# A change to a kernel

A Trainium2 kernel in raw Bass. Each change is traced through the code before it is run; then its result is given, and at the end why.

## The inputs

From the reference program:

~~~python
D_MODEL = 1024
BATCH = 1
SEQ = 2048
DEPTH = 1
CHUNK = 64
HEAD_DIM = 64
ROPE_THETA = 10000.0
EPS = 1e-6
NEG = -1e30
MIX_W = D_MODEL
SWA_WIDTH = MIX_W // 2
SWA_Q_HEADS = SWA_WIDTH // HEAD_DIM
SWA_KV_HEADS = 2
SWA_GROUP = SWA_Q_HEADS // SWA_KV_HEADS
SWA_WINDOW = 128
SWA_WIN_CHUNKS = SWA_WINDOW // CHUNK
DIFF_WIDTH = MIX_W - SWA_WIDTH
DIFF_V_DIM = 2 * HEAD_DIM
DIFF_HEADS = DIFF_WIDTH // DIFF_V_DIM
Q_BLOCK = 128
D_FF = -(-8 * D_MODEL // (3 * 256)) * 256
IN_WIDTHS = [SWA_Q_HEADS * HEAD_DIM, SWA_KV_HEADS * HEAD_DIM, SWA_KV_HEADS * HEAD_DIM,
             DIFF_HEADS * 2 * HEAD_DIM, DIFF_HEADS * 2 * HEAD_DIM, DIFF_HEADS * DIFF_V_DIM]
IN_W = sum(IN_WIDTHS)
IN_SPLITS = [int(v) for v in np.cumsum(IN_WIDTHS)[:-1]]
kernel_name = "hybrid_swa_sink_diff_attn_block"
_drawn_inputs = setup_inputs
def setup_inputs(seed: int = 0) -> dict:
    key = jax.random.key(seed)
    ks = jax.random.split(key, 16)
    nrm = lambda k, shape, scale: jax.random.normal(k, shape, dtype=jnp.float32) * scale
    gain = lambda k, shape: 1.0 + 0.02 * jax.random.normal(k, shape, dtype=jnp.float32)
    return {
        "x": nrm(ks[0], (BATCH, SEQ, D_MODEL), 1.0),
        "w_in": nrm(ks[1], (DEPTH, D_MODEL, IN_W), D_MODEL ** -0.5),
        "swa_sinks": nrm(ks[2], (DEPTH, SWA_Q_HEADS), 1.0),
        "diff_lambda_q1": nrm(ks[3], (DEPTH, HEAD_DIM), 0.1),
        "diff_lambda_k1": nrm(ks[4], (DEPTH, HEAD_DIM), 0.1),
        "diff_lambda_q2": nrm(ks[5], (DEPTH, HEAD_DIM), 0.1),
        "diff_lambda_k2": nrm(ks[6], (DEPTH, HEAD_DIM), 0.1),
        "diff_subln": gain(ks[7], (DEPTH, DIFF_V_DIM)),
        "w_out": nrm(ks[8], (DEPTH, MIX_W, D_MODEL), MIX_W ** -0.5),
        "norm_mix_pre": gain(ks[9], (DEPTH, D_MODEL)),
        "norm_mix_post": gain(ks[10], (DEPTH, D_MODEL)),
        "norm_ffn_pre": gain(ks[11], (DEPTH, D_MODEL)),
        "norm_ffn_post": gain(ks[12], (DEPTH, D_MODEL)),
        "w_gate": nrm(ks[13], (DEPTH, D_MODEL, D_FF), D_MODEL ** -0.5),
        "w_up": nrm(ks[14], (DEPTH, D_MODEL, D_FF), D_MODEL ** -0.5),
        "w_down": nrm(ks[15], (DEPTH, D_FF, D_MODEL), D_FF ** -0.5),
    }
def setup_inputs(seed=0):
    import zlib
    import numpy as np
    out = dict(_drawn_inputs(seed))
    spreads = {}
    factors = {'swa_sinks': 8.0,
     'diff_lambda_q2': 8.0,
     'diff_subln': 3.296,
     'norm_mix_post': 3.53,
     'norm_ffn_pre': 3.402,
     'norm_ffn_post': 5.009}
    for name, (base, spread) in spreads.items():
        noise = np.random.default_rng([zlib.crc32(name.encode()), seed]).standard_normal(out[name].shape)
        drawn = base * np.exp(spread * noise) if base else spread * noise
        out[name] = __import__('jax').numpy.asarray(drawn.astype(out[name].dtype))
    for name, factor in factors.items():
        out[name] = (out[name] * factor).astype(out[name].dtype)
    return out
~~~

## The kernel

This version passes the check below. Parts that the changes do not touch are left out, as marked.

~~~python
from collections import namedtuple
from contextlib import ExitStack
import numpy as np
import concourse.bass as bass
from concourse import mybir
F32 = mybir.dt.float32
F32R = mybir.dt.float32r
BF16 = mybir.dt.bfloat16
ALU = mybir.AluOpType
ACT = mybir.ActivationFunctionType
AX = mybir.AxisListType
P = 128
S = 2048
D = 1024
TILES = S // P
KC = D // P
# ... lines 17 to 44 left out
class Banks:
    def __init__(self, banks, keys):
        self.keys = keys
        self.place = {key: n for n, key in enumerate(keys)}
# ... lines 49 to 60 left out
        self.before = {}
# ... lines 62 to 117 left out
Ends = namedtuple("Ends", "store_q turn_q hi_q lo_q ident half consts_made swa_stored v_stored stored parts split")
def proj_phase(nc, m, ps, x, w_in, g_pre, sinks, rope, swa_t, q_s, k_s, v_s):
# ... lines 120 to 152 left out
    xb = m.sb("x", [P, 2, D])
    junk = m.sb("junk", [P, D], BF16)
# ... lines 155 to 200 left out
    stored = [m.sem(f"stored{n}") for n in range(2)]
    dv_copied, masked = m.sem("dv_copied"), m.sem("masked")
    d_projected, d_parts, d_roped, d_turned, d_hi_done, d_split, d_stored = (
        {kind: m.sem(f"d{kind}_{what}") for kind in "qk"}
        for what in ("projected", "parts", "roped", "turned", "hi_done", "split", "stored"))
# ... lines 206 to 250 left out
    def sync(sp, prefetch):
# ... lines 252 to 263 left out
        def load_pieces(first, end):
            for n in range(first, end):
                _, c, at, width = pieces[n]
                if n >= RAW:
                    sp.wait_ge(w_lo_done, n - RAW + 1)
                sp.dma_start(w_raw[:, n % RAW, 0:width], w_view[c, :, at:at + width]).then_inc(w_loaded[n % RAW], 16)
        def store_swa(t):
            sp.wait_ge(o_added, 2 * SG * (t + 1))
            sp.dma_start(swa_t[:, :, t * P:(t + 1) * P], o_sum[:, t % 2, :, :]).then_inc(stored[t % 2], 16)
# ... lines 273 to 283 left out
        load_pieces(0, 4)
        load_x(1)
        load_rope(0)
        load_pieces(4, 2 * KC)
        load_x(2)
        load_rope(1)
        load_pieces(2 * KC, 3 * KC)
        for i in range(PASS):
# ... lines 292 to 298 left out
            if i == 1:
                load_pieces(3 * KC, 4 * KC)
            if attending(i - 1):
                store_v(i - 1)
            if i == TILES - 1:
                load_pieces(4 * KC, 5 * KC)
# ... lines 305 to 310 left out
    def gpsimd(pool):
# ... lines 312 to 314 left out
        def rstd_of(n):
# ... lines 316 to 319 left out
            pool_rstd(pool, rstd[:, q:q + 1], ss[:, q:q + 1], D, half[:, :], pool_step, n + 1).then_inc(rstd_ready, 1)
# ... lines 321 to 513 left out
    def vector(dve, beside):
# ... lines 515 to 526 left out
        def weights_lo(first, end):
            for n in range(first, end):
                region, c, _, width = pieces[n]
                dve.wait_ge(w_hi_done, n + 1)
                dve.scalar_tensor_tensor(w_lo[region][:, c, 0:width], w_raw[:, n % RAW, 0:width], g_col[:, c:c + 1],
                                         w_hi[region][:, c, 0:width].bitcast(F32), ALU.mult, ALU.subtract)\
                    .then_inc(w_lo_done, 1)
# ... lines 534 to 614 left out
        def add_o(t):
            q = t % 2
            for g in range(SG):
                dve.wait_ge(o_copied, SG * t + g + 1)
                if t >= 2 and g == 0:
                    dve.wait_ge(stored[q], 16 * (t // 2))
# ... lines 621 to 626 left out
        weights_lo(0, 2)
        turned_lo(0)
        scale_x(1)
        weights_lo(2, 2 * KC)
        for i in range(PASS):
# ... lines 632 to 643 left out
            if i == 1:
                weights_lo(2 * KC, 3 * KC)
# ... lines 646 to 651 left out
            if i == TILES - 1:
                weights_lo(3 * KC, 4 * KC)
            if i == TILES:
                weights_lo(FIRST["dq"] + BY_POOL, 5 * KC)
# ... lines 656 to 671 left out
    def tensor(pe):
# ... lines 673 to 683 left out
        def project(n, kind, k, region, width, done):
            q = n % 2
            b = free(kind, k)
            for c in range(KC):
# ... lines 688 to 693 left out
                for j, (lhs, rhs) in enumerate(((xt_hi, w_hi), (xt_hi, w_lo), (xt_lo, w_hi))):
# ... lines 695 to 707 left out
        def score(t):
# ... lines 709 to 711 left out
            for j in range(4):
                b = free("s", t, j)
                for h in range(2):
                    for n, stack in enumerate((q_hl, q_lh)):
# ... lines 716 to 728 left out
        def attend(t):
            pe.wait_ge(v_split, t + 1)
            slots = (0,) if t == 0 else (0, 1)
            for g in range(SG):
                b = free("o", t, g)
                for slot in slots:
                    pe.wait_ge(at_lo_done, 4 * t + 2 * g + slot + 1)
                    for n, a in enumerate((at_hi, at_lo)):
# ... lines 737 to 784 left out
    return (Phase(sync, gpsimd, scalar, vector, tensor),
            Ends(last_store, last_turn, last_hi, last_lo, ident, half, consts_made, stored, dv_stored, d_stored, d_parts, d_split))
S_SLOTS, T_SLOTS, A_SLOTS, Q_SLOTS = 5, 2, 4, 4
KINDS = {
# ... lines 789 to 792 left out
    "C": ("DVE", (-2.79,)),
# ... lines 794 to 805 left out
def attention_plan():
    tiles_in_turn = list(range(1, TILES, 2)) + list(range(TILES - 2, -1, -2))
    chunks = [-(-(t + 1) // 4) for t in tiles_in_turn]
# ... lines 809 to 817 left out
    for h in range(DH):
        for s in range(steps):
            n = chunks[s]
            part = [min(4, tiles_in_turn[s] + 1 - 4 * c) / 4 for c in range(n)]
# ... lines 822 to 830 left out
            add("C", h, s, us=0.46, after=[("E", h, s, m, c) for m in range(2) for c in range(n)])
            for c in range(n):
                combine = COMBINED_BY[c]
                add(combine, h, s, c, after=[("C", h, s)],
# ... lines 835 to 849 left out
        for kind, (engine, shifts) in KINDS.items():
# ... lines 851 to 865 left out
    return tiles_in_turn, chunks, order
def diff_attn(nc, m_, ps, ends, q_s, k_s, v_s, lambdas, mixed):
    tiles_in_turn, chunks, order = attention_plan()
    steps = len(tiles_in_turn)
# ... lines 870 to 874 left out
    def width(s, c):
        return min(4, tiles_in_turn[s] + 1 - 4 * c) * P
# ... lines 877 to 880 left out
    q_hl = m_.sb("q_hl", [P, Q_SLOTS, 2, P], F32R)
    q_lh = m_.sb("q_lh", [P, Q_SLOTS, 2, P], F32R)
    probs = m_.sb("probs", [P, 2, 2, S])
    at = m_.sb("at", [P, A_SLOTS, 4, P])
    ident, half = ends.ident, ends.half
# ... lines 886 to 903 left out
    q_loaded = [m_.sem(f"q_loaded{n}") for n in range(Q_SLOTS)]
# ... lines 905 to 912 left out
    stored = [m_.sem(f"stored{n}") for n in range(2)]
# ... lines 914 to 924 left out
        kind = COPIED_BY[c]
# ... lines 926 to 932 left out
        at = slice(4 * P * c, 4 * P * (c + 1))
        sp.dma_start(keys[h][:, :, at].bitcast(F32), k_s[:, h, :, at])\
            .then_inc(keys_loaded[c], 16)
    def load_values(sp, h, c):
        at = slice(4 * c, 4 * (c + 1))
        sp.dma_start(values[h][:, at, :], v_s[:, h, at, :]).then_inc(values_loaded[c], 16)
    def load_q(sp, h, s):
        slot, t = s % Q_SLOTS, tiles_in_turn[s]
        src = q_s[t, :, h, :, :]
        sp.dma_start(q_hl[:, slot, :, :].bitcast(F32), src).then_inc(q_loaded[slot], 16)
        sp.dma_start(q_lh[0:HD, slot, :, :].bitcast(F32), src[HD:P, :, :]).then_inc(q_loaded[slot], 16)
        sp.dma_start(q_lh[HD:P, slot, :, :].bitcast(F32), src[0:HD, :, :]).then_inc(q_loaded[slot], 16)
    def store(sp, h, s):
        row = tiles_in_turn[s] * P
        wait_apart(sp, met, (normed, h * steps + s + 1))
        sp.dma_start(mixed[row:row + P, h * VD:(h + 1) * VD], o_norm[:, s % 2, :]).then_inc(stored[s % 2], 16)
    def head(sp, h, first, last, beside):
        for s in range(steps):
            if s + Q_SLOTS < steps or not last:
                wait_apart(sp, met, (scored, h * total["S"] + ordinal["S", s, 1, chunks[s] - 1]))
                if first and tiles_in_turn[s + Q_SLOTS if s + Q_SLOTS < steps else 0] == TILES - 1:
                    sp.wait_ge(ends.stored["q"], 16 * TILES)
                if s + Q_SLOTS < steps:
                    load_q(sp, h, s + Q_SLOTS)
                else:
                    load_q(sp, h + 1, s + Q_SLOTS - steps)
            if first and s == 1:
                ends.store_q(sp)
            if first and s == 2:
                sp.wait_ge(ends.stored["k"], 16 * TILES)
                load_keys(sp, 0, 3)
            if s >= STORE_LAG:
                store(sp, h, s - STORE_LAG)
            elif not first:
                store(sp, h - 1, steps + s - STORE_LAG)
            if not last and s % 2 == 1:
                c = s // 4
                if s % 4 == 1:
                    wait_apart(sp, met, (keys_loaded[c], 16 * h + 16))
                    load_keys(sp, h + 1, c)
                else:
                    wait_apart(sp, met, (values_loaded[c], 16 * h + 16))
# ... lines 975 to 995 stand in the diff
            head(sp, h, False, False, beside)
        head(sp, DH - 1, False, True, beside)
        for s in range(steps - STORE_LAG, steps):
            store(sp, DH - 1, s)
            beside(sp, DH - 1, s + STORE_LAG)
    def lam_on_vector(dve, u):
        if u == 6:
            dve.wait_ge(lam_loaded, 64)
            dve.tensor_tensor(lam_prod[:, 0, :], lam_in[:, 0, :], lam_in[:, 1, :], ALU.mult).then_inc(lam_step, 1)
            dve.tensor_tensor(lam_prod[:, 1, :], lam_in[:, 2, :], lam_in[:, 3, :], ALU.mult).then_inc(lam_step, 1)
            dve.wait_ge(lam_step, 2)
            dve.tensor_reduce(lam_dot[:, :], lam_prod[:, :, :], AX.X, ALU.add).then_inc(lam_step, 1)
        if u == 10:
            dve.wait_ge(lam_step, 4)
            dve.scalar_tensor_tensor(neg_lam[:, :], lam_dot[:, 1:2], LAMBDA_INIT, lam_dot[:, 0:1],
                                     ALU.subtract, ALU.subtract).then_inc(lam_step, 1)
    def lam_on_scalar(act, u):
        if u == 8:
            act.wait_ge(lam_step, 3)
            act.activation(lam_dot[:, :], lam_dot[:, :], ACT.Exp).then_inc(lam_step, 1)
    def gpsimd(pool, beside):
        met = (ends.consts_made, 3)
        def perform(h, what, s, *rest):
# ... lines 1019 to 1030 left out
            elif what == "N":
# ... lines 1032 to 1036 left out
                if s >= 2 or not isinstance(h, int) or h > 0:
                    waits.append((stored[q], 16 * (h * (steps // 2) + s // 2)))
# ... lines 1039 to 1070 left out
    def vector(dve, beside):
        dve.wait_ge(lam_step, 5)
        def perform(h, what, s, *rest):
# ... lines 1074 to 1094 left out
            elif what == "C":
# ... lines 1096 to 1105 left out
            elif what == "B":
                c, = rest
                cols = slice(4 * P * c, 4 * P * c + width(s, c))
                if c == COMBINED_BY.index("B"):
# ... lines 1110 to 1128 left out
    def tensor(pe, beside):
        def perform(h, what, s, *rest):
            if what == "S":
                m, c = rest
                n, w = ordinal["S", s, m, c] - 1, width(s, c)
                if m == 0 and c == 0:
                    slot_uses = steps // Q_SLOTS
                    pe.wait_ge(q_loaded[s % Q_SLOTS], 48 * (h * slot_uses + s // Q_SLOTS + 1))
                if m == 0 and s == chunks.index(c + 1):
                    pe.wait_ge(keys_loaded[c], 16 * h + 16)
                slot_left(pe, exp_done, h, "S", n + 1 - len(S_BANKS))
                if h == 0 and n == S_SLOTS - 1:
                    pe.wait_ge(ends.parts["k"], TILES)
                b = S_BANKS[n % len(S_BANKS)]
                for j, stack in enumerate((q_hl, q_lh)):
                    last = pe.matmul(ps[:, b, 0:w], stack[:, s % Q_SLOTS, m, :],
# ... lines 1145 to 1147 left out
            elif what == "T":
# ... lines 1149 to 1152 left out
                if h == 0 and n < len(T_BANKS):
                    pe.wait_ge(ends.parts["q"], TILES)
# ... lines 1155 to 1159 left out
            elif what == "V":
# ... lines 1161 to 1163 left out
                if s == chunks.index(c + 1):
# ... lines 1165 to 1167 left out
                elif c == 0:
                    pe.wait_ge(ends.split["q"], TILES)
                for j in range(width(s, c) // P):
                    last = pe.matmul(ps[:, O_BANK, 0:VD], at[:, n % A_SLOTS, j, :],
                                     values[h][:, 4 * c + j, :],
                                     start=(c == 0 and j == 0), stop=(4 * c + j == tiles_in_turn[s]))
                last.then_inc(attended, 1)
        heads(pe, perform, "PE", beside)
    def mixed_stored(eng, tile):
        for q in range(2):
            n = DH * steps // 2
            if tile is not None:
                s = tiles_in_turn.index(tile)
                n = (DH - 1) * steps // 2 + s // 2 + 1 if s % 2 == q else 0
            if n:
                eng.wait_ge(stored[q], 16 * n)
    def all_scores_read(pe):
        pe.wait_ge(exp_done, DH * total["S"])
    return (Phase(sync, gpsimd, scalar, vector, tensor),
            HeadsEnd(prefetch, lam_on_scalar, lam_on_vector, mixed_stored, all_scores_read, chunks))
class TailMap:
    def __init__(self, nc, ident, half):
# ... lines 1190 to 1201 stand in the diff
        self.s1 = at("ff_s1", [P, 2, HT], 65536)
        self.a_hi = at("ff_a_hi", [P, 7, HT], 69632, F32R)
        self.a_lo = at("ff_a_lo", [P, 7, HT], 90112, F32R)
        self.s = [at(f"ff_s{n}", [P, HT], off) for n, off in enumerate((104448, 106496, 108544, 157696))]
        self.go = at("ff_go", [P, 7, HT], 143360)
        self.post_row = at("ff_post_row", [P, D], 83968)
        self.junk = at("ff_junk", [P, D], 88064, BF16)
        self.half = at("ff_half", [P, 4], 211968)
        self.ss = at("ff_ss", [P, 2, 4], 212000)
        self.rstd = at("ff_rstd", [P, 4], 212032)
        self.op_w_raw = at("op_w_raw", [P, 8, HT], 32768)
        self.op_x = at("op_x", [P, 2, D], 49152)
        self.op_y_norm = at("op_y_norm", [P, 2, D], 57344)
        self.op_w_hi = [at(f"op_w_hi{n}", [P, KC, HT], off, F32R) for n, off in enumerate((73728, 110592))]
        self.op_w_lo = [at(f"op_w_lo{n}", [P, KC, HT], off, F32R) for n, off in enumerate((94208, 126976))]
        self.op_mt_hi = at("op_mt_hi", [P, 2, KC, P], 143360, F32R)
# ... lines 1218 to 1224 stand in the diff
        self.op_even = [at(f"op_even{n}", [P, 2, 4, P], off) for n, off in enumerate((188416, 192512))]
        self.op_odd = at("op_odd", [P, 6, 4, P], 196608)
        self.op_junk = at("op_junk", [P, D], 208896, BF16)
        self.op_ident, self.op_half = ident, half
        self.op_sub_col = at("op_sub_col", [P, 1], 211488)
        self.op_y_ss = at("op_y_ss", [P, 2, 2], 211520)
        self.op_y_rstd = at("op_y_rstd", [P, 2], 211552)
        self.op_x_ss = at("op_x_ss", [P, 2], 211584)
        self.op_x_rstd = at("op_x_rstd", [P, 2], 211616)
class OutProj:
    SC = QA // P
    RAW = 8
    T1, T2, T3, T4, B22, B12 = range(6)
    B11, B21 = range(2)
    def __init__(self, nc, m, ps, b, heads, x, swa_t, mixed, w_out, subln, g_post, g_ffn, x_mid, hop_s):
        self.last_chunk = [n - 1 for n in heads.chunks]
        self.mixed_stored, self.heads_scored, self.last_step = heads.mixed_stored, heads.all_scores_read, TILES - 1
        self.nc, self.ps, self.b = nc, ps, b
        self.x, self.swa_t, self.mixed, self.w_out, self.subln = x, swa_t, mixed, w_out, subln
        self.g_post, self.g_ffn, self.x_mid, self.hop_s = g_post, g_ffn, x_mid, hop_s
# ... lines 1245 to 1261 left out
        self.y_squared, self.y_normed, self.pool_step = m.sem("y_squared"), m.sem("y_normed"), m.sem("pool_step")
        self.y_rstd_ready, self.x_added, self.x_squared = m.sem("y_rstd_ready"), m.sem("x_added"), m.sem("x_squared")
        self.x_rstd_ready, self.h_ready, self.h_turned = m.sem("x_rstd_ready"), m.sem("h_ready"), m.sem("h_turned")
# ... lines 1265 to 1270 left out
        self.read_out = {"y": (self.y_normed, lambda t, n: 2 * t + n + 1), "m": (self.m_lo, lambda t: t + 1),
# ... lines 1272 to 1274 left out
    def h_bank(self, k, n):
        return self.t_banks.bank("h", k, n) if k < TILES - 2 else 2 * (k - TILES + 2) + n
# ... lines 1277 to 1281 left out
    def store_x(self, sp, k):
        sp.wait_ge(self.x_added, k + 1)
        sp.dma_start(self.x_mid[k * P:(k + 1) * P, :], self.b.op_x_new[:, k % 2, :]).then_inc(self.x_stored[k % 2], 16)
# ... lines 1285 to 1287 left out
        to = self.hop_s[pair, :, :, :, n * P:(n + 1) * P]
# ... lines 1289 to 1295 left out
    def load_pieces(self, sp, first, end):
        for i in range(first, end):
            n, c = self.pieces[i]
            if i >= self.RAW:
                sp.wait_ge(self.w_lo_done, i - self.RAW + 1)
            sp.dma_start(self.b.op_w_raw[:, i % self.RAW, :], self.w_out[c * P:(c + 1) * P, n * HT:(n + 1) * HT])\
                .then_inc(self.w_loaded[i % self.RAW], 16)
    def sync_beside(self, sp, h, s):
        b = self.b
        if h < DH - 1:
            return
        if s == 1:
            with self.nc.allow_non_contiguous_dma(reason="gains by column"):
                sp.dma_start(b.op_sub_col[:, :], self.subln.rearrange("(c p) -> p c", p=P)).then_inc(self.consts_loaded, 16)
            self.load_pieces(sp, 0, 4)
        if s == 3:
            self.load_pieces(sp, 4, 8)
        if s == 5:
            sp.dma_start(b.op_mix_row[:, :], self.g_post.unsqueeze(0).broadcast_to([P, D])).then_inc(self.rows_loaded, 16)
            sp.dma_start(b.op_ffn_row[:, :], self.g_ffn.unsqueeze(0).broadcast_to([P, D])).then_inc(self.rows_loaded, 16)
        if s == 7:
            for n in range(2):
                sp.dma_start(b.op_x[:, n, :], self.x[self.rows(n), :]).then_inc(self.x_loaded[n], 16)
        if s == 11:
# ... lines 1320 to 1328 stand in the diff
        for k in range(TILES):
            if k + 2 < TILES:
                sp.wait_ge(self.swa_lo, k + 1)
                sp.wait_ge(self.m_turned, k + 1)
                self.load_in(sp, k + 2)
            if k >= 1:
                self.store_x(sp, k - 1)
                if k + 1 < TILES:
                    sp.dma_start(b.op_x[:, 1 - k % 2, :], self.x[self.rows(k + 1), :]).then_inc(self.x_loaded[1 - k % 2], 16)
            if k >= 2:
                (self.store_even if k % 2 == 0 else self.store_odd)(sp, k - 2)
            if k == 10:
                for n in range(2):
                    sp.wait_ge(self.even_stored[n], 64)
                sp.wait_ge(self.odd_stored, 64)
                for n in range(2):
                    sp.dma_start(b.hop[n][:, 1, :, :].bitcast(F32), self.hop_s[0, :, n, :, :]).then_inc(self.hop_loaded[n], 16)
            between(k)
    def split_swa(self, pool, k):
        q = k % 2
# ... lines 1349 to 1351 left out
    def y_rstd_of(self, pool, k):
# ... lines 1353 to 1355 left out
        if k >= 2:
            pool.wait_ge(self.y_normed, 2 * k - 2)
        pool.tensor_tensor(rstd, total[:, q, 0:1], total[:, q, 1:2], ALU.add).then_inc(self.pool_step, 1)
        pool.wait_ge(self.pool_step, 3 * k + 1)
        pool_rstd(pool, rstd, rstd, D, self.b.op_half[:, :], self.pool_step, 3 * k + 2).then_inc(self.y_rstd_ready, 1)
    def add_x(self, pool, k):
# ... lines 1362 to 1366 left out
        pool.wait_ge(self.y_normed, 2 * k + 2)
        pool.tensor_tensor(self.b.op_x_new[:, q, :], self.b.op_y_norm[:, q, :], self.b.op_x[:, q, :], ALU.add)\
            .then_inc(self.x_added, 1)
    def x_rstd_of(self, pool, k):
# ... lines 1371 to 1374 left out
        pool_rstd(pool, self.b.op_x_rstd[:, q:q + 1], self.b.op_x_ss[:, q:q + 1], D, self.b.op_half[:, :], self.pool_step,
# ... lines 1376 to 1384 left out
    def gpsimd_beside(self, pool, *event):
        if event == ("A", DH - 1, self.last_step - 2, 0):
# ... lines 1387 to 1422 left out
    def square_x(self, act, k):
# ... lines 1424 to 1428 left out
        act.activation(self.b.op_junk[:, :], self.b.op_x_new[:, q, :], ACT.Square, accum_out=self.b.op_x_ss[:, q:q + 1])\
            .then_inc(self.x_squared, 1)
    def copy_h(self, act, k):
        q = k // 2 % 2
        if k == 1:
            self.mixed_stored(act, None)
        for n in range(2):
            act.wait_ge(self.h_turned, 2 * k + n + 1)
            if k % 2 == 0 and k >= 4 and n == 0:
                act.wait_ge(self.even_stored[q], 32 * (k // 4))
            if k % 2 == 1 and k >= 3 and n == 0:
                act.wait_ge(self.odd_stored, 16 * (k // 2))
            to = (self.b.op_even[q][:, (self.B11, self.B21)[n], :, :] if k % 2 == 0 else
                  self.b.op_odd[:, (self.B12, self.B22)[n], :, :])
            act.activation(to, self.ps[:, self.h_bank(k, n), :].rearrange("p (c n) -> p c n", n=P), ACT.Copy)\
                .then_inc(self.h_copied, 1)
    def hop_hi_half(self, act, n, e):
        hop = self.b.hop[n]
        act.wait_ge(self.hop_loaded[n], 16)
        act.activation(hop[:, 0, 2 * e:2 * e + 2, :], hop[:, 1, 2 * e:2 * e + 2, :].bitcast(F32), ACT.Copy).then_inc(self.hop_hi, 1)
    def weights_hi(self, act, first, end):
        b = self.b
        for i in range(first, end):
            n, c = self.pieces[i]
            act.wait_ge(self.w_loaded[i % self.RAW], 16 * (i // self.RAW + 1))
            if c == self.SC:
                act.wait_ge(self.sub_scaled, 1)
            act.activation(b.op_w_hi[n][:, c, :], b.op_w_raw[:, i % self.RAW, :], ACT.Copy,
                           scale=1.0 if c < self.SC else b.op_sub_col[:, 0:1]).then_inc(self.w_hi_done, 1)
    def scalar_beside(self, act, kind, h, s, *rest):
        end = self.last_step
        if h < DH - 1:
            return
# ... lines 1462 to 1468 stand in the diff
        if (kind, s) == ("Q", end - 2):
            self.weights_hi(act, 8, 10)
        if (kind, s) == ("H", end):
            self.weights_hi(act, 10, 12)
    def scalar(self, act, between):
        b = self.b
        self.weights_hi(act, 12, 16)
        for k in range(TILES):
            if k >= 1:
                self.square_y(act, k - 1)
            if k >= 2:
                self.copy_h(act, k - 2)
            if k + 1 < TILES:
                self.hi_swa(act, k + 1)
                self.hi_mix(act, k + 1)
            if k >= 1:
                self.square_x(act, k - 1)
            if 11 <= k < 15:
                self.hop_hi_half(act, (k - 11) // 2, (k - 11) % 2)
            between(k)
        self.square_y(act, TILES - 1)
    def lo_m(self, dve, k):
        q, b = k % 2, self.b
        dve.wait_ge(self.m_hi, k + 1)
        dve.tensor_tensor(b.op_mt_lo[:, q, self.SC:KC, :],
                          self.ps[:, self.t_banks.bank("m", k), :].rearrange("p (c n) -> p c n", n=P),
                          b.op_mt_hi[:, q, self.SC:KC, :].bitcast(F32), ALU.subtract).then_inc(self.m_lo, 1)
    def norm_y(self, dve, k):
        q, b = k % 2, self.b
        dve.wait_ge(self.y_rstd_ready, k + 1)
        if k >= 2:
            dve.wait_ge(self.x_added, k - 1)
        for n in range(2):
            at = slice(n * HT, (n + 1) * HT)
            dve.scalar_tensor_tensor(b.op_y_norm[:, q, at], self.ps[:, self.y_banks.bank("y", k, n), :], b.op_y_rstd[:, q:q + 1],
                                     b.op_mix_row[:, at], ALU.mult, ALU.mult).then_inc(self.y_normed, 1)
    def norm_x(self, dve, k):
        q, b = k % 2, self.b
# ... lines 1507 to 1513 stand in the diff
        dve.wait_ge(self.h_copied, 2 * k + 1)
        dve.tensor_tensor(odd[:, self.T1, :, :], odd[:, self.B12, :, :], even[:, self.B11, :, :], ALU.subtract)\
            .then_inc(self.t_made, 1)
        dve.wait_ge(self.h_copied, 2 * k + 2)
        dve.wait_ge(self.t_made, k)
        dve.tensor_tensor(odd[:, self.T2, :, :], odd[:, self.B22, :, :], odd[:, self.T1, :, :], ALU.subtract)\
            .then_inc(self.t_made, 1)
    def hop_lo_half(self, dve, n, e):
        dve.wait_ge(self.hop_hi, 2 * n + e + 1)
        at = self.b.hop[n][:, 1, 2 * e:2 * e + 2, :]
        dve.tensor_tensor(at, at.bitcast(F32), self.b.hop[n][:, 0, 2 * e:2 * e + 2, :].bitcast(F32), ALU.subtract)\
            .then_inc(self.hop_split, 1)
    def weights_lo(self, dve, first, end):
        b = self.b
        for i in range(first, end):
            n, c = self.pieces[i]
            dve.wait_ge(self.w_hi_done, i + 1)
            if c == self.SC:
                dve.wait_ge(self.sub_scaled, 1)
            dve.scalar_tensor_tensor(b.op_w_lo[n][:, c, :], b.op_w_raw[:, i % self.RAW, :], 1.0 if c < self.SC else b.op_sub_col[:, 0:1],
                                     b.op_w_hi[n][:, c, :].bitcast(F32), ALU.mult, ALU.subtract).then_inc(self.w_lo_done, 1)
    def vector_beside(self, dve, kind, h, s, *rest):
        b, end = self.b, self.last_step
        if h < DH - 1:
            return
# ... lines 1539 to 1549 stand in the diff
        b = self.b
        self.weights_lo(dve, 12, 16)
        dve.wait_ge(self.rows_loaded, 32)
        for k in range(TILES):
            if k >= 1:
                self.norm_y(dve, k - 1)
            if k >= 3 and k % 2 == 1:
                self.first_sums(dve, k - 2)
            if k + 1 < TILES:
                self.lo_m(dve, k + 1)
            if k >= 1:
                self.norm_x(dve, k - 1)
            if 11 <= k < 15:
                self.hop_lo_half(dve, (k - 11) // 2, (k - 11) % 2)
            between(k)
        self.norm_y(dve, TILES - 1)
    def turn_m(self, pe, k):
        pe.wait_ge(self.in_loaded[k % 2], 32 * (k // 2 + 1))
        self.t_banks.free(pe, self.read_out, k, None, "m")
        for j in range(DW // P):
# ... lines 1570 to 1572 left out
    def multiply(self, pe, n, k, first=0, end=KC):
        q, b = k % 2, self.b
        if n == 0 and first == 0:
            pe.wait_ge(self.swa_lo, k + 1)
        if first == 0:
            self.y_banks.free(pe, self.read_out, k, None, "y", n)
        for c in range(first, end):
            if n == 0 and c == self.SC:
                pe.wait_ge(self.m_lo, k + 1)
            if k == 0:
                pe.wait_ge(self.w_lo_done, n * KC + c + 1)
            for j, (lhs, rhs) in enumerate(((b.op_mt_hi, b.op_w_hi), (b.op_mt_hi, b.op_w_lo), (b.op_mt_lo, b.op_w_hi))):
                last = pe.matmul(self.ps[:, self.y_banks.bank("y", k, n), :], lhs[:, q, c, :], rhs[n][:, c, :],
                                 start=(c == 0 and j == 0), stop=(c == KC - 1 and j == 2))
        if end == KC:
            last.then_inc(self.multiplied, 1)
    def turn_h(self, pe, k):
        pe.wait_ge(self.h_ready, k + 1)
        for n in range(2):
            if k < TILES - 2:
                self.t_banks.free(pe, self.read_out, k, None, "h", n)
            elif n == 0:
# ... lines 1595 to 1601 stand in the diff
        end = self.last_step
        if event == ("V", DH - 1, end - 2, self.last_chunk[end - 2]):
            self.heads_scored(pe)
            self.turn_m(pe, 0)
            self.multiply(pe, 0, 0, 0, 2)
        if event == ("T", DH - 1, end - 1, 0):
            self.multiply(pe, 0, 0, 2, 4)
        if event == ("T", DH - 1, end, 0):
            self.multiply(pe, 0, 0, 4, KC)
    def tensor(self, pe):
        for k in range(TILES):
            if k > 0:
                self.multiply(pe, 0, k)
            if k + 1 < TILES:
                self.turn_m(pe, k + 1)
            self.multiply(pe, 1, k)
            if 1 <= k < TILES - 1:
                self.turn_h(pe, k - 1)
def out_proj_and_ffn(nc, m, om, ps, ends, heads, x, swa_t, mixed, w_out, subln, g_mix, g_ffn, hop_s, x_mid, g_s, y_s, w_gate, w_up, w_down,
                     g_post, out):
# ... lines 1622 to 1641 left out
    b = TailMap(nc, ends.ident, ends.half)
    op = OutProj(nc, om, ps, b, heads, x, swa_t, mixed, w_out, subln, g_mix, g_ffn, x_mid, hop_s)
    end = TILES - 1
    hop, keep, ring, w_raw, s1 = b.hop, b.keep, b.ring, b.w_raw, b.s1
    a_hi, a_lo, s, go = b.a_hi, b.a_lo, b.s, b.go
    y1, y2, ss, rstd, half, post_row = b.y1, b.y2, b.ss, b.rstd, b.half, b.post_row
# ... lines 1648 to 1659 left out
    y_normed, x_loaded, x_added, y_scaled = (m.sem(n) for n in ("y_normed", "x_loaded", "x_added", "y_scaled"))
    last_x_loaded = m.sem("last_x_loaded")
    y_stored, y_loaded, stored, last_stored = (m.sem(n) for n in ("y_stored", "y_loaded", "stored", "last_stored"))
# ... lines 1663 to 1677 left out
    def unit_source(n):
        p, g = divmod(n, UNITS)
        if g < UP:
# ... lines 1681 to 1684 left out
            lo, hi = slice(0, HT), slice(HT, D)
# ... lines 1686 to 1704 left out
    def sync(sp):
# ... lines 1706 to 1708 left out
        def load_hop(p, i):
            sp.dma_start(hop[i][:, 1, :, :].bitcast(F32), hop_s[p, :, i, :, :]).then_inc(hop_loaded[i], 16)
# ... lines 1711 to 1729 left out
        def up(p):
            for j in range(NJ):
# ... lines 1732 to 1741 left out
                if p == 1 and j == 0:
                    sp.wait_ge(y_stored, 64)
                    load_hop(1, 6)
# ... lines 1745 to 1774 left out
        def store_rows(tile, p, h, group, rows=range(4)):
            for k in rows:
                sp.wait_ge(x_added, 4 * group + k + 1)
                sp.dma_start(out[out_rows(p, h, k), :], tile[:, k, :]).then_inc(stored, 16)
        def down(p):
            for t in range(10, DOWN - 1):
                load_step(p, t)
                if p == 0 and t == 22:
                    sp.wait_ge(*product_done(0, UP - 1))
                    load_hop(1, 2)
                    load_hop(1, 3)
# ... lines 1786 to 1793 left out
                if t == 60:
                    load_x(b.x_in, p, 1, x_loaded)
                if p == 0 and t == 64:
                    sp.wait_ge(*step_split(0, 5 * NJ - 1))
                    load_hop(1, 0)
                    load_hop(1, 1)
# ... lines 1800 to 1802 left out
                    for v in range(2):
                        load_raw(1, 0, v, u)
            store_rows(y2, p, 1, 2 * p, (0, 1))
            load_step(p, DOWN - 1)
            store_rows(y2, p, 1, 2 * p, (2, 3))
            if p == 0:
                load_hop(1, 4)
                sp.wait_ge(stored, 64)
                load_hop(1, 5)
                sp.wait_ge(*step_split(0, DOWN - 1))
                for u in range(2):
                    for v in range(2):
                        load_raw(1, 1, v, u)
        def between(k):
            if k == 8:
                sp.wait_ge(op.w_lo_done, 2 * KC)
                for u in range(2):
                    for v in range(2):
                        load_raw(0, 0, v, u)
        op.sync(sp, between)
# ... lines 1823 to 1828 stand in the diff
                load_raw(0, 1, v, u)
        op.store_even(sp, end - 1)
        sp.wait_ge(op.h_turned, 2 * TILES)
# ... lines 1832 to 1838 stand in the diff
        sp.wait_ge(op.odd_stored, 16 * TILES // 2)
        load_hop(0, 6)
        sp.dma_start(post_row[:, :], g_post.unsqueeze(0).broadcast_to([P, D])).then_inc(post_loaded, 16)
        for p in range(PAIRS):
            up(p)
            down(p)
        for k in range(4):
            sp.wait_ge(x_added, 12 + k + 1)
            sp.dma_start(out[out_rows(1, 0, k), :], y1[:, k, :]).then_inc(last_stored, 16)
        sp.wait_ge(stored, 3 * 64)
        sp.wait_ge(last_stored, 64)
    def gpsimd(pool):
        op.gpsimd(pool)
        pool.memset(half[:, :], -0.5).then_inc(consts_made, 1)
        pool.wait_ge(consts_made, 1)
        def a_of(p, j):
            n = NJ * p + j
            pool.wait_ge(gated, 4 * n + 3)
            pool.wait_ge(go_stored[S1], 16 * n)
            pool.tensor_tensor(go[:, S1, :], go[:, C12, :], go[:, C22, :], ALU.add).then_inc(go_made, 1)
# ... lines 1859 to 1866 left out
        def rstd_of(group):
            pool.wait_ge(squared, 4 * group + 4)
            if group:
                pool.wait_ge(y_normed, 4 * group)
            pool_rstd(pool, rstd[:, :], ss[:, 0, :], D, half[:, :], pool_step, group + 1).then_inc(rstd_ready, 1)
# ... lines 1872 to 1877 left out
        pool.wait_ge(y_normed, 12)
        for k in range(4):
# ... lines 1880 to 1882 left out
            pool_rstd(pool, rstd[:, k:k + 1], ss[:, 0, k:k + 1], D, half[:, 0:1], pool_step, 3 + 2 * k + 2)\
                .then_inc(rstd_ready, 1)
    def scalar(act):
# ... lines 1886 to 1944 left out
        def down_step(p, t):
# ... lines 1946 to 1949 left out
            if c == NJ - 1 and i in (0, 2, 3):
                for k in range(4):
                    act.wait_ge(y_done, 4 * (7 * p + i) + k + 1)
                    to = {0: y1[:, k, 0:HT], 2: y1[:, k, HT:D], 3: y2[:, k, HT:D]}[i]
# ... lines 1954 to 1959 left out
            if 57 <= t < 61:
                act.wait_ge(y_added, 16 * p + 4 + t - 57 + 1)
                square(y2, 2 * p, t - 57)
            if p == 0 and 59 <= t < 63:
                hop_half(1, (t - 59) // 2, (t - 59) % 2)
            if p == 1 and 69 <= t < 73:
                k = t - 69
                act.wait_ge(y_added, 16 + 8 + k + 1)
                if k == 0:
                    act.wait_ge(rstd_ready, 3)
                act.wait_ge(squared, 12 + k)
                act.activation(b.junk[:, 0:HT], y1[:, k, HT:D], ACT.Square, accum_out=ss[:, 0, k:k + 1]).then_inc(squared, 1)
        def between(k):
            if k == 12:
                hi_until(1)
            if k == end:
                hi_until(5)
        op.scalar(act, between)
        for p in range(PAIRS):
            for g in range(UP):
                j, q = divmod(g, 14)
                if j > 0 and q == 0:
# ... lines 1982 to 1991 stand in the diff
                    op.square_x(act, end)
                if p == 0 and g in (4, 6, 8, 10):
                    hop_half(0, g // 2 + 1, 0)
                    hop_half(0, g // 2 + 1, 1)
                if p == 1 and g in (2, 3, 5, 6, 9, 10):
                    i, e = ((4, 0), (4, 1), (5, 0), (5, 1), (6, 0), (6, 1))[(2, 3, 5, 6, 9, 10).index(g)]
                    hop_half(1, i, e)
            for t in range(DOWN):
                down_step(p, t)
        for k in range(4):
            act.wait_ge(y_added, 16 + 12 + k + 1)
            act.wait_ge(squared, 16 + k)
            act.activation(b.junk[:, 0:HT], y1[:, k, 0:HT], ACT.Square, accum_out=ss[:, 1, k:k + 1]).then_inc(squared, 1)
    def vector(dve):
        done = [0]
        def lo_until(n):
            while done[0] <= min(n, PAIRS * UNITS - 1):
                n_ = done[0]
                dve.wait_ge(w_hi_done, n_ + 1)
# ... lines 2011 to 2032 left out
        def s_of(p, j, x, v):
# ... lines 2034 to 2036 left out
            first, second = slice(0, HT), slice(HT, D)
# ... lines 2038 to 2095 left out
        def norm(y, group, k):
# ... lines 2097 to 2099 left out
            dve.scalar_tensor_tensor(y[:, k, :], y[:, k, :], rstd[:, k:k + 1], post_row[:, :], ALU.mult, ALU.mult)\
                .then_inc(y_normed, 1)
        def add_x(y, x, group, k):
            dve.wait_ge(x_loaded, 64 * group + 64)
            dve.wait_ge(y_normed, 4 * group + k + 1)
# ... lines 2105 to 2112 left out
        def down_step(p, t):
            if t in (0, 1):
                up_slot(p, NJ - 1, 14 + t)
            if 4 * NJ <= t < 4 * NJ + 4:
                k = t - 4 * NJ
                dve.wait_ge(y_copied, 12 * p + 8 + k + 1)
                add_bank(y2[:, k, HT:D], 4 + k).then_inc(y_added, 1)
            if t in (5 * NJ, 5 * NJ + 1):
                for k in range(2 * (t - 5 * NJ), 2 * (t - 5 * NJ) + 2):
                    dve.wait_ge(y_done, 4 * (7 * p + 4) + k + 1)
                    dve.tensor_copy(y2[:, k, 0:HT], ps[:, k, :]).then_inc(y_added, 1)
            if t in (6 * NJ, 6 * NJ + 1):
                for k in range(2 * (t - 6 * NJ), 2 * (t - 6 * NJ) + 2):
                    dve.wait_ge(y_done, 4 * (7 * p + 5) + k + 1)
                    add_bank(y1[:, k, HT:D], 4 + k).then_inc(y_added, 1)
# ... lines 2128 to 2144 left out
            if t in (63, 65, 69, 71):
                norm(y2, 2 * p, (63, 65, 69, 71).index(t))
            if t in (64, 68, 70, 72):
                add_x(y2, b.x_in, 2 * p, (64, 68, 70, 72).index(t))
# ... lines 2149 to 2163 left out
        for p in range(PAIRS):
            for g in range(UP):
# ... lines 2166 to 2191 left out
                if p == 1 and g in (2, 3, 5, 6, 9, 10):
                    i, e = ((4, 0), (4, 1), (5, 0), (5, 1), (6, 0), (6, 1))[(2, 3, 5, 6, 9, 10).index(g)]
# ... lines 2194 to 2208 left out
    def tensor(pe):
        def multiply_up(p, j, q):
# ... lines 2211 to 2237 left out
            for c in range(4):
                at = slice(c * P, (c + 1) * P)
                for x_, (w, h) in enumerate(((a_hi, 0), (a_hi, 1), (a_lo, 0))):
# ... lines 2241 to 2244 left out
        def multiply_down(p, t):
# ... lines 2246 to 2248 left out
            for k in range(4):
# ... lines 2250 to 2262 left out
                for x_, (g, w) in enumerate(((a_hi, a_hi), (a_hi, a_lo), (a_lo, a_hi))):
# ... lines 2264 to 2270 left out
        def multiply_last(p, first):
            for k in range(4):
                for t in range(first, DOWN):
# ... lines 2274 to 2277 left out
                    for x_, (g, w) in enumerate(((a_hi, a_hi), (a_hi, a_lo), (a_lo, a_hi))):
# ... lines 2279 to 2294 left out
def hybrid_block(nc, x, w_in, sinks, lambda_q1, lambda_k1, lambda_q2, lambda_k2, subln, w_out, g_mix_pre, g_mix_post,
                 g_ffn_pre, g_ffn_post, w_gate, w_up, w_down, rope, out):
    def scratch(name, shape):
        return nc.dram_tensor(name, shape, F32, kind="Internal").ap()
# ... lines 2299 to 2303 left out
    x_mid = scratch("x_mid", (S, D))
    hop_s = scratch("hop_s", (2, P, 7, KC // 2, HT))
    g_s = scratch("g_s", (2, 7, FC // 2, P, HT))
    y_s = scratch("y_s", (4, P, D))
    with ExitStack() as ctx:
        pm, hm = Memory(nc, ctx, "pp", PROJ_PLACES), Memory(nc, ctx, "da", HEADS_PLACES)
        om, m = Memory(nc, ctx, "op"), Memory(nc, ctx, "ff")
        ps = m.psum()
        proj, ends = proj_phase(nc, pm, ps, x, w_in, g_mix_pre, sinks, rope, swa_t, q_s, k_s, v_s)
        heads, heads_end = diff_attn(nc, hm, ps, ends, q_s, k_s, v_s, [lambda_q1, lambda_k1, lambda_q2, lambda_k2], mixed)
        over = [semaphore for semaphore in pm.semaphores if semaphore is not ends.consts_made]
        for semaphore in over:
            nc.release_semaphore(semaphore)
        tail, op = out_proj_and_ffn(nc, m, om, ps, ends, heads_end, x, swa_t, mixed, w_out, subln, g_mix_post, g_ffn_pre,
                                    hop_s, x_mid, g_s, y_s, w_gate, w_up, w_down, g_ffn_post, out)
        def pe_beside(pe, *event):
            if event == ("S", 0, 1, 1, 0):
                ends.turn_q(pe)
            op.tensor_beside(pe, *event)
        def act_beside(act, *event):
            if event == ("E", 0, 0, 1, 0):
                ends.hi_q(act)
            op.scalar_beside(act, *event)
        def dve_beside(dve, *event):
            if event == ("R", 0, 1, 1, 0):
                ends.lo_q(dve)
            op.vector_beside(dve, *event)
        def pool_beside(pool, *event):
            if event == ("N", 1, 0):
                first, kept, last = over[0].num, ends.consts_made.num, over[-1].num
# ... lines 2334 to 2362 left out
        m.semaphores += [ends.consts_made, *hm.semaphores, *om.semaphores]
# ... lines 2364 to 2374 left out
def kernel(**inputs):
# ... lines 2376 to 2380 left out
    for name in ('w_gate', 'w_up'):
        laid_out[name] = laid_out[name].reshape(KC, P, FC, P).transpose(2, 1, 0, 3).reshape(FC, P, D)
    laid_out['w_down'] = laid_out['w_down'].reshape(FC // 2, 2, P, 2, D // 2).transpose(3, 0, 2, 1, 4)\
        .reshape(2, FC // 2, P, D)
# ... lines 2385 to 2391 left out
    args.append(nc.dram_tensor("out_0_dram", (S, D), _mybir.dt.float32, kind="ExternalOutput").ap())
    hybrid_block(nc, *args)
    r = _run(nc, [arrays], core_ids=[0])
    return r.results[0]["out_0_dram"].reshape(1, S, D)
~~~

## The check

Each version is built for the chip and then run in the instruction-level simulator with its race detector on. The run must end, and the outputs must be finite and agree with the reference within bounds. A version can fail by a data race, a semaphore race, a deadlock, NaN or inf, wrong values, a read of memory that it has not written, or a refusal by the build. The simulator fills memory that was never written with NaN and refuses most reads of bytes that still belong to an earlier tile.

## Change 1, to the kernel above

~~~diff
--- before.py
+++ after.py
@@ -975,21 +975,21 @@
                     load_values(sp, h + 1, c)
             beside(sp, h, s)
     def prefetch(sp, u):
-        if u == 4:
+        if u == 3:
             for q in ends.swa_stored + ends.v_stored:
                 sp.wait_ge(q, 16 * TILES // 2)
             for n, vec in enumerate(lambdas):
                 sp.dma_start(lam_in[:, n, :], vec.unsqueeze(0).broadcast_to([P, HD])).then_inc(lam_loaded, 16)
-            for c in range(4):
-                load_values(sp, 0, c)
+        if u in (4, 8, 12, 13):
+            load_values(sp, 0, (4, 8, 12, 13).index(u))
         if u in (6, 10, 14):
             c = (u - 6) // 4
             sp.wait_ge(ends.stored["k"], 16 * 4 * (c + 1))
             load_keys(sp, 0, c)
-        for s in range(Q_SLOTS):
-            if u == tiles_in_turn[s] + 4:
-                sp.wait_ge(ends.stored["q"], 16 * (tiles_in_turn[s] + 1))
-                load_q(sp, 0, s)
+        if u in (5, 7, 9, 11):
+            s = (u - 5) // 2
+            sp.wait_ge(ends.stored["q"], 16 * (tiles_in_turn[s] + 1))
+            load_q(sp, 0, s)
     def sync(sp, beside):
         head(sp, 0, True, False, beside)
         for h in range(1, DH - 1):
@@ -1190,12 +1190,12 @@
         def at(name, shape, offset, dt=F32):
             return nc.alloc_sbuf_tensor_at(name, shape, dt, offset=MAP_BASE + offset)
         self.hop = [at(f"ff_hop{n}", [P, 2, 4, HT], off, F32R) for n, off in
-                    enumerate((0, 16384, 110592, 126976, 176128, 159744, 192512))]
+                    enumerate((0, 16384, 110592, 126976, 159744, 176128, 192512))]
         self.keep = at("ff_keep", [P, FC // 2, HT], 0)
         self.y_back = at("ff_y_back", [P, 4, D], 110592)
         self.x_back = at("ff_x_back", [P, 4, D], 126976)
-        self.x_in = at("ff_x_in", [P, 4, D], 176128)
-        self.y2 = at("ff_y2", [P, 4, D], 159744)
+        self.x_in = at("ff_x_in", [P, 4, D], 159744)
+        self.y2 = at("ff_y2", [P, 4, D], 176128)
         self.y1 = at("ff_y1", [P, 4, D], 192512)
         self.w_raw = at("ff_w_raw", [P, 2, 2, 2, D], 32768)
         self.ring = at("ff_ring", [P, 16, HT], 32768)
@@ -1218,7 +1218,7 @@
         self.op_mt_lo = at("op_mt_lo", [P, 2, KC, P], 151552, F32R)
         self.op_swa_in = at("op_swa_in", [P, 2, QA // P, P], 159744)
         self.op_mix_in = at("op_mix_in", [P, 2, DW], 163840)
-        self.op_h_row = at("op_h_row", [P, D], 167936)
+        self.op_h_row = [at("op_h_row", [P, D], 167936)] * (TILES - 1) + [at("op_last_h_row", [P, D], 83968)]
         self.op_mix_row = at("op_mix_row", [P, D], 172032)
         self.op_x_new = at("op_x_new", [P, 2, D], 176128)
         self.op_ffn_row = at("op_ffn_row", [P, D], 184320)
@@ -1320,9 +1320,10 @@
             self.load_in(sp, 0)
         if s == 12:
             self.load_in(sp, 1)
+            self.load_pieces(sp, 8, 10)
+        if s == 13:
+            self.load_pieces(sp, 10, 12)
         if s == self.last_step:
-            self.load_pieces(sp, 8, 12)
-        if s == self.last_step + 1:
             self.load_pieces(sp, 12, 16)
     def sync(self, sp, between):
         b = self.b
@@ -1462,7 +1463,7 @@
         if kind == "E" and rest == (1, self.last_chunk[s]):
             if 8 <= s:
                 self.weights_hi(act, s - 8, s - 7)
-            if s == end - 1:
+            if s == end - 2:
                 self.hi_swa(act, 0)
             if s == end:
                 self.hi_mix(act, 0)
@@ -1507,7 +1508,7 @@
         dve.wait_ge(self.x_rstd_ready, k + 1)
         if k >= 1:
             dve.wait_ge(self.h_turned, 2 * k)
-        dve.scalar_tensor_tensor(b.op_h_row[:, :], b.op_x_new[:, q, :], b.op_x_rstd[:, q:q + 1], b.op_ffn_row[:, :],
+        dve.scalar_tensor_tensor(b.op_h_row[k][:, :], b.op_x_new[:, q, :], b.op_x_rstd[:, q:q + 1], b.op_ffn_row[:, :],
                                  ALU.mult, ALU.mult).then_inc(self.h_ready, 1)
     def first_sums(self, dve, k):
         odd, even = self.b.op_odd, self.b.op_even[k // 2 % 2]
@@ -1539,11 +1540,11 @@
         if (kind, s) == ("C", 8):
             dve.wait_ge(self.consts_loaded, 16)
             dve.tensor_scalar(b.op_sub_col[:, :], b.op_sub_col[:, :], 1.0 - LAMBDA_INIT, None, ALU.mult).then_inc(self.sub_scaled, 1)
-        if kind == "C" and s > 8:
+        if kind == "C" and 8 < s < end - 2:
             self.weights_lo(dve, s - 9, s - 8)
         if (kind, s) == ("P", end - 2):
-            self.weights_lo(dve, 7, 8)
             self.lo_m(dve, 0)
+            self.weights_lo(dve, 4, 8)
         if (kind, s) == ("P", end - 1):
             self.weights_lo(dve, 8, 12)
     def vector(self, dve, between):
@@ -1595,7 +1596,7 @@
                 pe.wait_ge(self.y_normed, 2 * k + 2)
             for j in range(4):
                 at = (4 * n + j) * P
-                last = pe.transpose(self.ps[:, self.h_bank(k, n), j * P:(j + 1) * P], self.b.op_h_row[:, at:at + P],
+                last = pe.transpose(self.ps[:, self.h_bank(k, n), j * P:(j + 1) * P], self.b.op_h_row[k][:, at:at + P],
                                     self.b.op_ident[:, :])
             last.then_inc(self.h_turned, 1)
     def tensor_beside(self, pe, *event):
@@ -1823,6 +1824,9 @@
         sp.wait_ge(op.multiplied, 2 * TILES)
         load_hop(0, 2)
         load_hop(0, 3)
+        sp.wait_ge(op.y_normed, 2 * TILES)
+        sp.wait_ge(op.h_turned, 2 * (TILES - 1))
+        load_hop(0, 4)
         op.store_x(sp, end)
         for u in range(2):
             for v in range(2):
@@ -1832,7 +1836,6 @@
         for n in range(2):
             sp.wait_ge(op.x_stored[n], 16 * TILES // 2)
         sp.wait_ge(op.even_stored[0], 32 * TILES // 4)
-        load_hop(0, 4)
         load_hop(0, 5)
         op.store_odd(sp, end)
         sp.wait_ge(op.even_stored[1], 32 * TILES // 4)
@@ -1982,10 +1985,11 @@
                     up_slot(p, j - 1, 14)
                 if p == 0 and g == 2:
                     hop_half(0, 2, 1)
-                    op.copy_h(act, end - 1)
                 if p == 0 and g == 5:
                     op.copy_h(act, end)
                 up_slot(p, j, q)
+                if p == 0 and g == 2:
+                    op.copy_h(act, end - 1)
                 hi_until(UNITS * p + g + 6)
                 if p == 0 and g == 1:
                     hop_half(0, 2, 0)
~~~

### Trace

1. Hunks in order.
- `prefetch`: lambda loads move from u 4 to u 3 with their waits; value chunks load at u 4, 8, 12, 13; q loads are rewritten.
- `TailMap`: `hop[4]`/`hop[5]` and `x_in`/`y2` swap offsets 159744 and 176128.
- `op_h_row` becomes a list of 16, the last entry at 83968.
- `sync_beside`: pieces 8-9 at s 12, 10-11 at s 13, 12-15 at s 15.
- `scalar_beside`: `hi_swa(0)` moves from E of s 14 to E of s 13.
- `norm_x` and `turn_h` index `op_h_row[k]`.
- `vector_beside`: `weights_lo` pieces 4 to 7 gather at P of s 13, after `lo_m(0)`.
- Tail `sync`: `load_hop(0, 4)` moves up behind two new waits.
- Tail `scalar`: `copy_h(act, end - 1)` moves behind `up_slot` at g 2.

2. Prefetch, q part. `tiles_in_turn` starts 1, 3, 5, 7, so the old test `u == tiles_in_turn[s] + 4` gave u = 5, 7, 9, 11 for s = 0..3. The new `(u - 5) // 2` gives the same pairs, with the same wait 16 * (tile + 1), for example 32 at u = 5. Identical.

3. Prefetch, values and lambdas. `load_values` for c = 0 stays at u 4; c = 1, 2, 3 come later. The attention PE waits on `values_loaded[c]`, so lateness costs only time. At u 3 the queue waits for all `swa_stored` and `v_stored` to reach 128 before the lambda DMA, so the protection moves with the loads. Can that wait stand ahead of the last store on the same SP queue? The calls of `store_swa` and `prefetch` in the loop are left out. `store_v(i - 1)` is printed, but the origin of u is not. This stays a small open risk of a hang.

4. Does the swap keep its pairs? Each buffer is 16384 bytes. Before, `x_in` shared with `hop[4]` and `y2` with `hop[5]`; the same pairs hold now. In `down`, `load_hop(1, 5)` follows `sp.wait_ge(stored, 64)`, which covers the four y2 row stores of 16, and `load_hop(1, 4)` follows the issue of rows that have `x_added`, hence the last reads of `x_in`. Within the FFN the reuse order is unchanged.

5. The swap against output-projection buffers. `hop[4]` is now 159744..176128: `op_swa_in` to 163840, `op_mix_in` to 167936, `op_h_row` to 172032, `op_mix_row` to 176128. The load fills half 1 only, 167936..176128, that is `op_h_row` and `op_mix_row`. Last reader of `op_mix_row`: `norm_y(15)`, and `sp.wait_ge(op.y_normed, 2 * TILES)` waits for 32. Last readers of the old `op_h_row`: the transposes of k = 14, giving `h_turned` 30, which is the wait `2 * (TILES - 1)`. Half 0 is later written by ScalarE behind `hop_loaded[4]`; `op_swa_in` and `op_mix_in` were consumed before the multiplies of k 15, and `multiplied` 32 was waited for. The data in `hop_s[0]` was complete at k = 10: `even_stored` 64 each and `odd_stored` 64 cover tiles 0..7.

6. `hop[5]` is 176128..192512: `op_x_new`, `op_ffn_row` from 184320, `op_even[0]` from 188416. Its load fills 184320..192512. Before it stand `h_turned` 32 (so `norm_x(15)` has read the row), `x_stored` 128 and `even_stored[0]` = 128, four even tiles of 32. The DVE read of `op_even[0]` in `first_sums(13)` precedes the earlier odd store, by `t_made`, as far as printed. Covered.

7. `op_last_h_row`, 83968..88064, lies in `op_w_hi[0]` (73728..90112), chunks 5 and 6. Who still reads them at `norm_x(15)`? The last are matmuls n = 0 of k 15. `norm_x(15)` waits `x_rstd_ready` 16, which follows `x_added`, `y_normed` and the sum over both y halves, hence the matmuls. `a_hi` ends at 69632 + 14336 = 83968, exactly below; `junk` starts at 88064. `post_row` has the same bytes, but its DMA follows `h_turned` 32. The write by DVE under the new name precedes the PE read through `h_ready` 16. List length 15 + 1 = 16, so index 15 is legal.

8. Would the earlier h_turned 30 wait hang SP? Held back behind it are `store_x(15)`, `load_raw(0, 1, ..)` and `store_even(14)`. `turn_h(14)` needs `h_ready` 15 and `y_normed` 30. ScalarE at g 2 calls `hi_until(8)`, inside the first 14 units fed by `load_raw(0, 0, ..)` at k 8. No printed need runs back to the held DMAs.

9. Weight pieces. Split counts: C at s 9..12 does pieces 0..3 (w_lo_done 4); P at s 13 does 4..7 (8); P at s 14 does 8..11; `vector` does 12..15. Each of the 16 once, in order. Loads: piece 8 wants w_lo_done 1, piece 9 wants 2, at s 12; pieces 10, 11 want 3, 4 at s 13, all from C events up to s 12. Pieces 12..15 at s 15 want 5..8, from P of s 13.

10. Is there a cycle there? P of s 13 waits `m_hi` 1 and `w_hi_done` 8; ScalarE supplies both in E of s 15 (`weights_hi(7, 8)`, then `hi_mix(0)`). The former code also put `weights_lo(7, 8)` and `lo_m(0)` at this event, with the same two requirements. `hi_mix(0)` needs `turn_m(0)` after V of s 13. The matmuls at that event and at T of s 14 need w_lo_done up to 4, already given by C of s 12; those at T of s 15 need m_lo 1 and 5..8. SP blocks at s 15 with stores through 15 - STORE_LAG issued. N of s waits the store of s - 2, and P of s 13 precedes its own N, so a moderate lag suffices; the value is left out. Slot reuse of `op_w_raw` is ordered by w_lo_done, itself behind the hi copy.

11. `hi_swa(0)` at E of s 13 needs `load_in(0)`, issued by SP at s 11 after score and store waits for earlier steps. `last_chunk[13]` is 1 (tile 4, two chunks), so the event exists. It writes `op_mt_hi` one step earlier; which heads buffer lies at 143360 is in left-out `HEADS_PLACES`. The load does not depend on E of s 14 by any printed line.

12. `copy_h(14)` after `up_slot(0, 0, 2)`. It drains banks 0 and 1 (`h_bank`). A cycle would need PE product 0 or 1 to want one of those banks. The bank choice of `multiply_up` is left out; banks 0..3 hold tiles 14 and 15, leaving 4..7 for the first products, which would fit the move. Its `even_stored[1]` wait, 96, covers tiles 2, 6, 10, stored long before.

13. The riskiest new access is the early `load_hop(0, 4)` over `op_h_row` and `op_mix_row`; the two waits on `op.y_normed` and `op.h_turned` close it. The remaining doubts are hangs at u 3 and at g 2, neither shown by a printed line. The forecast is a pass.

Verdict before the run: it passes the check (chance of passing: 75 in 100).

### Result

The version passed the check. It also gave the right result on a Trainium2 chip.

## Why change 1 passed

A near version failed with a data race:

~~~text
RaceCondition: Single-core race (core 0)
READ(op_w_raw_146) without proper synchronization with prior op WRITE(op_w_raw_146) that updates op_w_loaded3 to 32, but this READ only waited on op_w_loaded3 >= 16. The prior op is SDMA packets on HWDGE queue of SP (qSPDynamicHW) engines 0,1,2,3,4,5,6,7,8,9,10,11,12,13,14,15 (#477 on engine 0).
Prior Instruction I-1112 :  SP DMACopy wait:S[op_w_lo_done]>=4 out=[dt.float32@op_w_raw_146_set+1536:[[4096, 128], [1, 512]]] in=[dt.float32@in_w_out_dram_set+393728:[[1024, 128], [1, 512]]] queue=qSPDynamicHW mode=Copy oob_is_err=True cce_op=AluOpType.bypass single_packet=False ant_dge_precooked=True  update:S[op_w_loaded3]+=16
[cut]
~~~

From that version to this one:

~~~diff
--- before.py
+++ after.py
@@ -1544,5 +1544,4 @@
             self.weights_lo(dve, s - 9, s - 8)
         if (kind, s) == ("P", end - 2):
-            self.weights_lo(dve, 3, 4)
             self.lo_m(dve, 0)
             self.weights_lo(dve, 4, 8)
~~~

The easiest place to break is the reuse of the eight `op_w_raw` slots. The load of piece i waits only `self.w_lo_done` at `i - self.RAW + 1`, a count that is right only if each piece is split once, in order. Here `if kind == "C" and 8 < s < end - 2:` covers s = 9 to 12, pieces 0 to 3. P of s 13 then does `self.weights_lo(dve, 4, 8)`, P of s 14 does 8 to 11, and `vector` does 12 to 15. After the fourth increment nothing on VectorE reads slot 3 again until piece 11.

The near version added `self.weights_lo(dve, 3, 4)` at P of s 13, a second split of piece 3. The printed write, I-1112, is piece 11: slot offset 1536 is 3 × 512, and source offset 393728 is 384 × 1024 + 512. It waits `op_w_lo_done` >= 4, which the first split already gave. The second split waits only `w_hi_done` >= 4, which carries `op_w_loaded3` >= 16, not 32. The reader's line is cut, so that read is the likely partner. The extra increment would also let piece 12's wait for 5 be met before piece 4 is split (not run).

The rule comes from the code; the message confirms the pair's counts.

The trace in hindsight. The forecast was right. Step 9 decided it: it recounts 0 to 3, 4 to 7, 8 to 11 and 12 to 15, "Each of the 16 once, in order", which is what the near version broke. Recounted and correct: 167936 to 176128 for half 1 of `hop[4]`, 73728 + 5 × 2048 = 83968, the `h_turned` counts 30 and 32, and the `even_stored` waits 96 and 128. Steps 3, 8, 10, 11 and 12 leaned on left-out lines (`store_swa` calls, the feed of the first 14 units, `STORE_LAG`, `HEADS_PLACES`, the `multiply_up` banks). The result settles the hangs feared at u 3 and at g 2 for this version.

To carry over. When split work is regrouped between events and a slot reload waits on its running count, list every piece over all events and check that each is done exactly once and in order.
